# A change to a kernel

A Trainium2 kernel in Tile for eight cores. Each change is traced through the code before it is run; then its result is given, and at the end why.

## The inputs

From the reference program:

~~~python
D_MODEL = 1024
BATCH = 1
SEQ = 512
DEPTH = 2
N_MEM = 256
HEAD_DIM = 128
DN_HEADS = D_MODEL // HEAD_DIM
FOX_HEADS = D_MODEL // HEAD_DIM
MEM_HEADS = 4
MIX_WIDTH = D_MODEL
MEM_WIDTH = MEM_HEADS * HEAD_DIM
D_FF = 4 * D_MODEL
CONV_WIDTH = 4
CHUNK = 64
Q_BLOCK = 128
EPS = 1e-6
N_DN = (DEPTH + 1) // 2
N_FOX = DEPTH // 2
DN_IN = 4 * MIX_WIDTH + 2 * DN_HEADS + MEM_WIDTH
FOX_IN = 4 * MIX_WIDTH + FOX_HEADS + MEM_WIDTH
OUT_IN = MIX_WIDTH + MEM_WIDTH
kernel_name = "hybrid_deltanet_fox_memory_decoder"
_drawn_inputs = setup_float32
def setup_float32(seed: int = 0) -> dict:
    key = jax.random.key(0)
    ks = jax.random.split(key, 20)
    f32 = jnp.float32
    def dense(k, shape, fan_in):
        return jax.random.normal(k, shape, f32) * fan_in ** -0.5
    def gain(k, shape):
        return 1.0 + 0.02 * jax.random.normal(k, shape, f32)
    dt = jnp.exp(jax.random.uniform(ks[9], (N_DN, DN_HEADS), f32, math.log(1e-3), math.log(1e-1)))
    return {
        "x": jax.random.normal(ks[0], (BATCH, SEQ, D_MODEL), f32),
        "mem": jax.random.normal(ks[1], (BATCH, N_MEM, D_MODEL), f32),
        "mem_norm_w": gain(ks[2], (D_MODEL,)),
        "w_mem_kv": dense(ks[3], (D_MODEL, 2 * MEM_WIDTH), D_MODEL),
        "mem_k_norm_w": gain(ks[4], (HEAD_DIM,)),
        "norm1_w": gain(ks[5], (DEPTH, D_MODEL)),
        "dn_w_in": dense(ks[6], (N_DN, D_MODEL, DN_IN), D_MODEL),
        "dn_conv_w": dense(ks[7], (N_DN, CONV_WIDTH, 3 * MIX_WIDTH), CONV_WIDTH),
        "dn_a_log": jnp.log(jax.random.uniform(ks[8], (N_DN, DN_HEADS), f32, 1.0, 16.0)),
        "dn_dt_bias": dt + jnp.log(-jnp.expm1(-dt)),
        "dn_o_norm_w": gain(ks[10], (N_DN, HEAD_DIM)),
        "fox_w_in": dense(ks[11], (N_FOX, D_MODEL, FOX_IN), D_MODEL),
        "fox_f_bias": jax.random.uniform(ks[12], (N_FOX, FOX_HEADS), f32, 1.0, 4.0),
        "fox_q_norm_w": gain(ks[13], (N_FOX, HEAD_DIM)),
        "fox_k_norm_w": gain(ks[14], (N_FOX, HEAD_DIM)),
        "memq_norm_w": gain(ks[15], (DEPTH, HEAD_DIM)),
        "w_out": dense(ks[16], (DEPTH, OUT_IN, D_MODEL), OUT_IN),
        "norm2_w": gain(ks[17], (DEPTH, D_MODEL)),
        "w_mlp1": dense(ks[18], (DEPTH, D_MODEL, D_FF), D_MODEL),
        "w_mlp2": dense(ks[19], (DEPTH, D_FF, D_MODEL), D_FF),
    }
def setup_float32(seed=0):
    import zlib
    import numpy as np
    out = dict(_drawn_inputs(seed))
    spreads = {}
    factors = {'mem_norm_w': 8.0,
     'mem_k_norm_w': 8.0,
     'norm1_w': 3.099,
     'dn_o_norm_w': 5.026,
     'fox_q_norm_w': 8.0,
     'fox_k_norm_w': 8.0,
     'memq_norm_w': 8.0}
    for name, (base, spread) in spreads.items():
        noise = np.random.default_rng([zlib.crc32(name.encode()), seed]).standard_normal(out[name].shape)
        drawn = base * np.exp(spread * noise) if base else spread * noise
        out[name] = __import__('jax').numpy.asarray(drawn.astype(out[name].dtype))
    for name, factor in factors.items():
        out[name] = (out[name] * factor).astype(out[name].dtype)
    return out
def setup_inputs():
    return {k: jnp.asarray(v).astype(jnp.bfloat16) for k, v in setup_float32(0).items()}
~~~

## The kernel

This version passes the check below. Parts that the changes do not touch are left out, as marked.

~~~python
import numpy as np
import ml_dtypes
import concourse.bass as bass
from concourse import mybir
BF = mybir.dt.bfloat16
F32 = mybir.dt.float32
ALU = mybir.AluOpType
ACTF = mybir.ActivationFunctionType
AX = mybir.AxisListType
P = 128
T = 512
TB = 256
NB = T // TB
CB = TB // P
EPS = 1e-6
GROUP = [list(range(8))]
ALL = ("core_a", "core_b", "hbm")
LEVELS = (1, 2, 4, 8, 16, 32, 64)
def input_shard_spec():
    return {
        "w_out": (None, None, ALL),
        "w_mlp1": (None, None, ALL),
        "w_mlp2": (None, ALL, None),
        "norm2_w": (None, ALL),
        "dn_a_log": (None, ALL),
        "dn_dt_bias": (None, ALL),
        "fox_f_bias": (None, ALL),
    }
def _tables():
    idx = np.arange(P)
    eye = np.eye(P, dtype=np.float32)
    upper = (idx[:, None] <= idx[None, :]).astype(np.float32)
    neg = []
    for s in LEVELS:
        bi, bj = idx[:, None] // s, idx[None, :] // s
        neg.append(-((bi % 2 == 1) & (bj == bi - 1)).astype(np.float32))
    return np.concatenate([eye, upper, upper.T] + neg, axis=1).astype(ml_dtypes.bfloat16)
class Planner:
    LAT = 0.13
    def __init__(self):
        self.clock = {"V": 0.0, "S": 0.0, "G": 0.0, "PE": 0.0, "SP": 0.0}
        self.dma = 0.5
        self.ready = {}
        self.done = {}
        self.end = 0.0
        self.now = 0.0
    @staticmethod
    def is_ap(a):
        return hasattr(a, "tensor") and hasattr(a, "shape")
    @staticmethod
    def span(ap):
        try:
            dims = list(ap.ap)
            row = dims[0][0]
            lo = int(ap.offset) % row if row else int(ap.offset)
            return ap.tensor.name, lo, lo + 1 + sum(st * (n - 1) for st, n in dims[1:])
        except Exception:
            return ap.tensor.name, 0, 1 << 30
    def at(self, ap):
        name, lo, hi = self.span(ap)
        return max([t for (a, b), t in self.ready.get(name, {}).items() if a < hi and lo < b], default=0.0)
    def put(self, ap, t):
        name, lo, hi = self.span(ap)
        self.ready.setdefault(name, {})[lo, hi] = max(t, self.ready.get(name, {}).get((lo, hi), 0.0))
    def engine(self, eng, key):
        plan = self
        class Proxy:
            def __getattr__(self, name):
# ... lines 69 to 71 left out
                def call(*args, **kw):
                    plan.cur = None
                    plan.note(key, name, args, kw)
                    r = f(*args, **kw)
                    try:
# ... lines 77 to 83 left out
                    if fn in ('mm',): ln = fr.f_back.f_lineno; fn = fr.f_back.f_code.co_name
                    print('PLAN', nm, key, name, getattr(plan,'sid',-1), fn, ln, plan.cur)
                    return r
                return call
        return Proxy()
    def note(self, key, name, args, kw):
# ... lines 90 to 100 left out
        if name == "dma_start":
            nbytes = n * out.shape[0] * mybir.dt.size(out.dtype)
            run = out.shape[-1] * mybir.dt.size(out.dtype)
            self.dma = max(self.dma, 0.5) + nbytes / 345e3 * (2 if run < 512 else 1)
            for o in outs:
                self.put(o, self.dma + 1.7)
            return
        dep = max([self.at(a) for a in ins_] + [self.at(o) - 0.2 for o in outs] + [self.now])
        start = max(self.clock[key], dep)
        f32 = any(a.dtype == F32 for a in ins_)
# ... lines 111 to 126 left out
        self.end = max(self.end, end + self.LAT)
    def run(self, *streams):
        live = [dict(bias=b, gen=g, time=0.0, flag=None, i=i) for i, (b, g) in enumerate(streams)]
        while live:
            ready = [s for s in live if s["flag"] is None or s["flag"] in self.done]
            assert ready, [s["flag"] for s in live]
            for s in ready:
                if s["flag"] is not None:
                    s["time"], s["flag"] = max(s["time"], self.done[s["flag"]]), None
            s = min(ready, key=lambda s: (s["time"] + s["bias"], s["i"]))
            self.end = self.now = s["time"]
            self.sid = s['i']
            try:
                r = next(s["gen"])
            except StopIteration:
                live.remove(s)
                continue
            s["time"] = self.end
            if r is not None:
                if r[0] == "flag":
                    s["flag"] = r[1]
                elif r[0] == "tile":
                    s["time"] = max(s["time"], self.at(r[1]))
                elif r[0] == "at":
                    s["time"] = max(s["time"], r[1])
                elif r[0] == "bias":
                    s["bias"] = r[1]
def kernel(tc, ins, outs):
    nc = tc.nc
    out = outs[0]
    plan = Planner()
    V, S, G = plan.engine(nc.vector, "V"), plan.engine(nc.scalar, "S"), plan.engine(nc.gpsimd, "G")
    PE, SP = plan.engine(nc.tensor, "PE"), plan.engine(nc.sync, "SP")
# ... lines 160 to 165 left out
    with (
        tc.tile_pool(name="const", bufs=1) as const,
        tc.tile_pool(name="wts", bufs=1) as wts,
        tc.tile_pool(name="keep", bufs=1) as keep,
        tc.tile_pool(name="work", bufs=2) as work,
        tc.psum_pool(name="psum", bufs=8) as psum,
    ):
        def ps(shape, dtype=F32):
            return psum.tile(shape, dtype, name="ps", tag="ps")
        SHARED = {
# ... lines 176 to 182 left out
        def wk(shape, dtype, name, bufs=None):
            if name in SHARED:
                tag, bufs = SHARED[name]
                return work.tile(shape, dtype, name=name, tag=tag, bufs=bufs)
            if bufs is None:
                return work.tile(shape, dtype, name=name, tag=name)
            return work.tile(shape, dtype, name=name, tag=name, bufs=bufs)
        def mm(o, l, r, start, stop):
            return PE.matmul(o, l, r, start=start, stop=stop, skip_group_check=True)
        ones1 = const.tile([P, P], BF, name="ones1")
        V.memset(ones1[:], 1.0)
        warm = ps([P, P])
        for _ in range(30):
            mm(warm[:], ones1[:], ones1[:], True, True)
        xw = [keep.tile([P, 8, TB], BF, name=f"xw{b}", tag=f"ev2{b}") for b in range(NB)]
        S.preload_act_table_set("natural_log_exp_and_others")
        x2d = ins["x"][0]
        x_tm = wts.tile([P, 4, 1024], BF, name="x_tm", tag="w1_1")
        x_src = x2d.rearrange("(n p) d -> p n d", p=P)
        bft = const.tile([P, 10 * P], BF, name="bft")
        vecA = const.tile([8, P], BF, name="vecA")
        vecB = const.tile([32, P], BF, name="vecB")
        V.memset(vecB[:], 0.0)
        dn_w = wts.tile([P, 5, 8, P], BF, name="dn_w", tag="w2_1")
        fx_w = wts.tile([P, 8, 5 * P + 1], BF, name="fx_w")
# ... lines 208 to 210 left out
        def load_dn(j, eng):
            eng.dma_start(out=dn_w[:, j], in_=dsrc[:, :, bass.ds(hcol + j * 1024, P)])
        convr = const.tile([4, 3, P], BF, name="convr")
        t_x, t_w = {}, {}
        SP.dma_start(out=x_tm[:, 0, :], in_=x_src[:, 0, :])
        SP.dma_start(out=bft[:, 0:P], in_=bf_tab[:, 0:P])
        SP.dma_start(out=x_tm[:, 1, :], in_=x_src[:, 1, :])
        t_x[0] = plan.dma + 1.7
        SP.dma_start(out=vecA[:], in_=ins["norm1_w"][0, :].rearrange("(k p) -> k p", p=P))
        SP.dma_start(out=convr[:], in_=ins["dn_conv_w"][0].rearrange("t (j c) -> t j c", j=3)[:, :, bass.ds(hcol, P)])
        load_dn(1, SP)
        t_w[1] = plan.dma + 1.7
        for n in range(2, 4):
            SP.dma_start(out=x_tm[:, n, :], in_=x_src[:, n, :])
        t_x[1] = plan.dma + 1.7
        dn_ab = wts.tile([P, 8, 16], BF, name="dn_ab")
        SP.dma_start(out=dn_ab[:], in_=dsrc[:, :, 4096:4112])
        SP.dma_start(out=bft[:, P:], in_=bf_tab[:, P:])
        t_bft = plan.dma + 1.7
        load_dn(0, SP)
        t_w[0] = plan.dma + 1.7
        load_dn(2, SP)
        t_w[2] = plan.dma + 1.7
        load_dn(3, SP)
        t_w[3] = plan.dma + 1.7
        sc3 = const.tile([P, 3], BF, name="sc3")
        for j, nm in enumerate(("dn_a_log", "dn_dt_bias", "fox_f_bias")):
# ... lines 238 to 245 left out
        mem_tm = keep.tile([P, 2, 1024], BF, name="mem_tm", tag="part1")
        SP.dma_start(out=mem_tm[:], in_=ins["mem"][0].rearrange("(n p) d -> p n d", p=P))
        mw = wts.tile([P, 2, 8, P], BF, name="mw")
# ... lines 249 to 252 left out
        xres = keep.tile([P, 4, P], BF, name="xres")
        SP.dma_start(out=xres[:], in_=x_src[:, :, bass.ds(hcol, P)])
        wo, wom, w1, w2 = [], [], [], []
        def load_layer(l):
            a = wts.tile([P, 8, P], BF, name=f"wo{l}")
            b = wts.tile([P, 4, P], BF, name=f"wom{l}")
            SP.dma_start(out=a[:], in_=ins["w_out"][l, 0:1024, :].rearrange("(k p) c -> p k c", p=P))
            SP.dma_start(out=b[:], in_=ins["w_out"][l, 1024:1536, :].rearrange("(k p) c -> p k c", p=P))
            c = wts.tile([P, 8, 512], BF, name=f"w1_{l}", tag=f"w1_{l}")
            SP.dma_start(out=c[:], in_=ins["w_mlp1"][l].rearrange("(k p) c -> p k c", p=P))
            d = wts.tile([P, 4 + l, 1024], BF, name=f"w2_{l}", tag=f"w2_{l}")
            SP.dma_start(out=d[:, 0:4, :], in_=ins["w_mlp2"][l].rearrange("(k p) c -> p k c", p=P))
            wo.append(a), wom.append(b), w1.append(c), w2.append(d)
# ... lines 266 to 272 left out
        fpt = const.tile([P, 4, P], F32, name="fpt")
        identF, triF, cmask, cmaskT = (fpt[:, i, :] for i in range(4))
        id4 = const.tile([P, 4, P], BF, name="id4")
        ident4 = id4[:].rearrange("p a i -> p (a i)")
        def tables():
            V.tensor_copy(triF, maskU)
            V.tensor_scalar(cmaskT, maskU, 1.0, 1e30, op0=ALU.subtract, op1=ALU.mult)
            for i in range(4):
                G.tensor_copy(id4[:, i, :], ident)
            G.tensor_scalar(cmask, bft[:, 2 * P : 3 * P], 1.0, 1e30, op0=ALU.subtract, op1=ALU.mult)
        onesm = const.tile([P, P], BF, name="onesm")
        V.memset(onesm[:], 1.0 / 128)
        onef = const.tile([P, P], F32, name="onef")
        V.memset(onef[:], 1.0)
        onemf = const.tile([P, P], F32, name="onemf")
        V.memset(onemf[:], 1.0 / 128)
        vA = const.tile([P, 20], F32, name="vA")
        vB = const.tile([P, 32], F32, name="vB")
        def col(i, n=1):
            return vA[:, i : i + n] if i < 20 else vB[:, i - 20 : i - 20 + n]
        RS = float(P) ** -0.5
        fq_s = const.tile([P, 3], F32, name="fq_s")
        diag = const.tile([P, 12, P], BF, name="diag")
        def columns_a():
            vps = ps([P, 8], BF)
            PE.transpose(vps[:], vecA[:], ident[0:8, 0:8])
            V.tensor_copy(vA[:, 0:8], vps[:])
        def columns_c():
            vps = ps([P, 3, 4], BF)
            for j in range(3):
                PE.transpose(vps[:, j, :], convr[:, j, :], ident[0:4, 0:4])
            V.tensor_copy(vA[:, 8:20], vps[:].rearrange("p j t -> p (j t)"))
        def columns_b():
            vps = ps([P, 32], BF)
            PE.transpose(vps[:], vecB[:], ident[0:32, 0:32])
            V.tensor_copy(vB[:], vps[:])
            V.tensor_scalar(fq_s[:, 0:1], col(FQ), RS, None, op0=ALU.mult)
            V.tensor_scalar(fq_s[:, 1:3], col(MQ, 2), RS, None, op0=ALU.mult)
        def diagonals(j):
            for t in range(4):
                (V if j == 1 else G).tensor_scalar(diag[:, 4 * j + t, :], ident, col(CONV + 4 * j + t), None, op0=ALU.mult)
        eps_t = const.tile([P, 1], F32, name="eps_t")
        V.memset(eps_t[:], EPS)
        eps1 = eps_t[:, 0:1]
        ACT_E = mybir.EngineType.Activation
        def rsqrt(dst, src, bias=None, scale=1.0, power=-0.5):
            if bias is None:
                S.activation(dst, src, ACTF.Ln, scale=scale)
            else:
                S.activation(dst, src, ACTF.Ln, bias=bias, scale=scale)
            S.activation(dst, dst, ACTF.Exp, scale=power)
        def sumsq_bc(src_sq, ones, n=TB):
            o = ps([P, 512])
            mm(o[:, 0:n], ones[:], src_sq, True, True)
            return o
        def gather(name, dst, src, pat, kind):
            n = 1
            for d in list(dst.shape)[1:]:
                n *= d
            t = plan.at(src) + 0.95 + n * mybir.dt.size(dst.dtype) * 3.6e-4
            plan.put(dst, t)
            with tc.collective(replica_groups=GROUP, shared_outs=[dst], sems=1, stream=name) as cc:
                (recv,) = cc.sems
                inc = cc.remote_dma_broadcast_einops(dst, src, remote_sem=recv, **{kind: pat})
                cc.wait_inc(recv, inc, acquire=[dst])
        def bcast(cols, n):
            o = ps([P, n, P])
            for c in range(n):
                g = wk([P, P], F32, "gb", 4)
                V.tensor_scalar(g[:], onef[:], cols[:, c : c + 1], None, op0=ALU.mult)
                mm(o[:, c, :], g[:], identF, True, True)
            return o
        rs_tm = keep.tile([P, 4], F32, name="rs_tm")
        rs_bc = keep.tile([P, T], F32, name="rs_bc")
        def sumsq_rows(src, dst, eng):
            junk = wk([P, 1024], BF, "junk")
            if eng is S:
                S.activation(junk[:], src, ACTF.Square, accum_out=dst)
            else:
                V.scalar_tensor_tensor(junk[:], src, 1.0, src, op0=ALU.mult, op1=ALU.mult, accum_out=dst)
        def x_transpose(b):
            for kk in range(4):
                tp = ps([P, 2, TB], BF)
                for k in range(2):
                    for c in range(CB):
                        n = CB * b + c
                        PE.transpose(tp[:, k, c * P : (c + 1) * P], x_tm[:, n, (kk * 2 + k) * P : (kk * 2 + k + 1) * P], ident)
                if kk % 2:
                    for k in range(2):
                        S.mul(xw[b][:, kk * 2 + k, :], tp[:, k, :], col(N1 + kk * 2 + k))
                else:
                    V.tensor_tensor(xw[b][:, kk * 2 : kk * 2 + 2, :], tp[:], col(N1 + kk * 2, 2).to_broadcast([P, 2, TB]), ALU.mult)
                yield
        ss_x = keep.tile([P, 4], F32, name="ss_x")
        def x_sumsq(b):
            for c in range(CB):
                n = CB * b + c
                sumsq_rows(x_tm[:, n, :], ss_x[:, n : n + 1], S)
        def x_rstd(b):
            r = rs_tm[:, b * CB : (b + 1) * CB]
            rsqrt(r, ss_x[:, b * CB : (b + 1) * CB], eps1, 1.0 / 1024)
        def x_bcast(b):
            o = bcast(rs_tm[:, b * CB : (b + 1) * CB], CB)
            V.tensor_copy(rs_bc[:, b * TB : (b + 1) * TB], o[:].rearrange("p c i -> p (c i)"))
        def split_weights(w, off, name):
            w32 = keep.tile([P, 8, P], F32, name=name + "_32", tag="ev10" if name == "wq" else "ev11")
            lo = const.tile([P, 8, P], BF, name=name + "_lo")
            G.tensor_tensor(w32[:], w, col(off, 8).to_broadcast([P, 8, P]), ALU.mult)
            G.tensor_copy(w, w32[:])
            yield
            G.tensor_tensor(lo[:], w32[:], w, ALU.subtract)
            pairs[name] = (w, lo[:])
        pairs = {}
        def norm_split(dst_hi, dst_lo, raw, gain, n):
# ... lines 387 to 389 left out
            o = ps([P, 512])
            mm(o[:, 0:n], onemf[:], sq[:, 0:n], True, True)
            yield
            r = wk([P, 256], F32, "mr")
# ... lines 394 to 402 left out
        mk_h = keep.tile([P, 256], BF, name="mk_h")
        mk_l = keep.tile([P, 256], BF, name="mk_l")
        memv = keep.tile([P, 2, P], BF, name="memv")
        def mem_kv():
            mT = keep.tile([P, 8, 256], BF, name="mT", tag="part0")
# ... lines 408 to 424 left out
            S.copy(rmb[:], bc[:].rearrange("p c i -> p (c i)"))
            yield from split_weights(mw[:, 0], MEMN, "wk")
            G.tensor_tensor(wv, wv, col(MEMN, 8).to_broadcast([P, 8, P]), ALU.mult)
            yield
# ... lines 429 to 436 left out
            yield
            yield from norm_split(mk_h[:], mk_l[:], kr[:], col(MK), 256)
            for n in range(2):
                vp = ps([P, P])
# ... lines 441 to 444 left out
        def mem_attn(l, qp, rstd, dst, nb):
# ... lines 446 to 450 left out
            ql = wk([P, 256], BF, "mql", 1)
            yield from norm_split(qh[:, 0:w], ql[:, 0:w], qr[:, 0:w], fq_s[:, 1 + l : 2 + l], w)
            yield ("flag", "mem_kv")
            pT = wk([P, 2, 256], BF, "mpT", 1)
            for c in range(nb):
                sl = slice(c * P, (c + 1) * P)
                sp = ps([P, 256])
                mm(sp[:], qh[:, sl], mk_h[:], True, False)
                mm(sp[:], qh[:, sl], mk_l[:], False, False)
                mm(sp[:], ql[:, sl], mk_h[:], False, True)
                yield
                nmax = wk([P, 1], F32, "mnm")
                V.tensor_reduce(nmax[:], sp[:], axis=AX.X, op=ALU.max, negate=True)
                yield
                pe_ = wk([P, 256], BF, "mp")
                sm = wk([P, 1], F32, "msm")
                S.activation(pe_[:], sp[:], ACTF.Exp, bias=nmax[:], accum_out=sm[:])
                yield
                V.reciprocal(sm[:], sm[:])
# ... lines 470 to 482 left out
        cpre = keep.tile([P, 3, T + 4], BF, name="cpre")
        V.memset(cpre[:, :, 0:3], 0.0)
        qs_ = [None] * NB
        g_sb = keep.tile([P, 4], F32, name="g_sb")
        beta = keep.tile([P, 4], F32, name="beta")
        sc3f = const.tile([P, 3], F32, name="sc3f")
        negA = const.tile([P, 1], F32, name="negA")
        def softplus(dst, src, n, tag):
            ab = wk([P, n], F32, tag + "_ab")
            S.activation(ab[:], src, ACTF.Abs)
            e = wk([P, n], F32, tag + "_e")
            S.activation(e[:], ab[:], ACTF.Exp, scale=-1.0)
            S.activation(e[:], e[:], ACTF.Ln, bias=1.0)
            V.scalar_tensor_tensor(dst, src, 0.0, e[:], op0=ALU.max, op1=ALU.add)
        gcum = keep.tile([P, 4], F32, name="gcum")
        negegc = keep.tile([P, 4], F32, name="negegc")
        ab = keep.tile([P, 4, 2], F32, name="ab")
        def gates(b):
            bs = slice(b * CB, (b + 1) * CB)
            pp = ps([P, CB, 16])
            for c in range(CB):
                for k in range(8):
                    mm(pp[:, c, :], xw[b][:, k, c * P : (c + 1) * P], dn_ab[:, k, :], k == 0, k == 7)
            yield
            for c in range(CB):
                n = b * CB + c
                V.tensor_scalar(ab[:, n, :].rearrange("p (j o) -> p j o", o=1), pp[:, c, :].rearrange("p (j h) -> p j h", j=2)[:, :, bass.ds(pid, 1)],
                                rs_tm[:, n : n + 1], None, op0=ALU.mult)
            yield
            be, g = beta[:, bs], g_sb[:, bs]
            av = wk([P, CB], F32, "av")
            V.tensor_scalar(av[:], ab[:, bs, 0], sc3f[:, 1:2], None, op0=ALU.add)
            V.tensor_scalar(be, ab[:, bs, 1], -80.0, None, op0=ALU.max)
            yield
            S.activation(be, be, ACTF.Exp, scale=-1.0)
            softplus(g, av[:], CB, "sp0")
            yield
            V.tensor_scalar(g, g, negA[:], None, op0=ALU.mult)
            V.tensor_scalar(be, be, 1.0, None, op0=ALU.add)
            V.reciprocal(be, be)
            yield
            gps = ps([P, CB + 1, P])
            mm(gps[:, CB, 0:CB], triF, g, True, True)
            for c in range(CB):
                n = b * CB + c
                gb = wk([P, P], F32, "gb", 4)
                V.tensor_scalar(gb[:], onef[:], g_sb[:, n : n + 1], None, op0=ALU.mult)
                mm(gps[:, c, :], gb[:], triF, True, True)
            yield
            V.tensor_copy(gcum[:, bs], gps[:, CB, 0:CB])
            df = wk([P, CB, P], F32, "df")
            for c in range(CB):
                n = b * CB + c
                V.scalar_tensor_tensor(df[:, c, :], gps[:, c, :], gcum[:, n : n + 1], cmaskT, op0=ALU.subtract, op1=ALU.add)
            yield
            decm = wk([P, CB, P], BF, "decm")
            S.activation(decm[:], df[:], ACTF.Exp)
            eg = wk([P, CB, P], F32, "eg")
            S.activation(eg[:], gps[:, 0:CB, :], ACTF.Exp)
            dec = wk([P, CB, 1], F32, "dec")
            S.activation(dec[:], df[:, :, P - 1 : P], ACTF.Exp)
            S.activation(negegc[:, bs], gcum[:, bs], ACTF.Exp)
            V.tensor_scalar(negegc[:, bs], negegc[:, bs], -1.0, None, op0=ALU.mult)
            yield
            dmb = wk([P, CB, P], BF, "dmb")
            for c in range(CB):
                n = b * CB + c
                V.tensor_scalar(dmb[:, c, :], decm[:, c, :], beta[:, n : n + 1], None, op0=ALU.mult)
            gc[b] = (eg, dec, decm, dmb)
            done(("gates", b))
            yield
        gc = {}
        zg = {}
        qkv = {}
        silu = {}
        state = [None]
        mix0 = {}
        def done(flag):
            plan.done[flag] = max(plan.end, plan.now)
        def dn_proj(b, j):
            t0 = b * TB
            pp = ps([P, TB])
            for k in range(8):
                mm(pp[:], dn_w[:, j, k, :], xw[b][:, k, :], k == 0, k == 7)
            yield ("flag", ("rs", b))
            if j < 3:
                V.tensor_tensor(cpre[:, j, 3 + t0 : 3 + t0 + TB], pp[:], rs_bc[:, t0 : t0 + TB], ALU.mult)
                done(("cpre", b, j))
            else:
                vz = vzraw[b]
                V.tensor_tensor(vz[:, 1, :], pp[:], rs_bc[:, t0 : t0 + TB], ALU.mult)
        vzraw = {}
        def silu_exp(dst, y, t):
            V.tensor_scalar(t, y, -80.0, None, op0=ALU.max)
            yield
            S.activation(t, t, ACTF.Exp, scale=-1.0)
            yield
            S.activation(t, t, ACTF.Ln, bias=1.0)
            yield
            S.activation(t, t, ACTF.Exp, scale=-1.0)
            yield
            V.tensor_tensor(dst, y, t, ALU.mult)
        def conv(dst, b, j):
            t0 = b * TB
            for tap in range(4):
                mm(dst, diag[:, 4 * j + tap, :], cpre[:, j, t0 + tap : t0 + tap + TB], tap == 0, tap == 3)
        def vz_gen(b):
            vz = keep.tile([P, 4, TB], F32, name=f"vz{b}", tag=f"evx{b}")
            vzraw[b] = vz
            yield ("at", t_w[2])
            yield from dn_proj(b, 2)
            yield ("at", t_w[3])
            yield from dn_proj(b, 3)
            if b:
                yield ("flag", ("cpre", b - 1, 2))
            yield ("flag", ("diag", 2))
            cp = ps([P, TB])
            conv(cp[:], b, 2)
            yield
            V.tensor_copy(vz[:, 0, :], cp[:])
            yield
            s = keep.tile([P, 2, TB], BF, name=f"vzs{b}")
            t = wk([P, 2, TB], F32, f"rv{b}", 1)
            yield from silu_exp(s[:], vz[:, 0:2, :], t[:])
            silu[b, 2] = s[:, 0, :]
            zg[b] = s[:, 1, :]
            done(("vz", b))
            yield
        norm = {}
        kqt = {}
        def head_norm(b, j, scale):
            yield ("at", t_w[j])
            yield from dn_proj(b, j)
            if b:
                yield ("flag", ("cpre", b - 1, j))
            yield ("flag", ("diag", j))
            cp = ps([P, TB])
            conv(cp[:], b, j)
            yield
            if b not in kqt:
                kqt[b] = wk([P, 2, TB], F32, f"rv{b}", 1)
            t = kqt[b][:, j, :]
            o = keep.tile([P, TB], BF, name=f"hn{j}{b}")
            y = wk([P, TB], BF, f"silu{j}{b}", 1)
            yield from silu_exp(y[:], cp[:], t)
            yield
            sq = o
            V.tensor_tensor(sq[:], y[:], y[:], ALU.mult)
            yield
            ssp = ps([P, TB])
            mm(ssp[:], ones1[:], sq[:], True, True)
            yield
            rsqrt(t, ssp[:], eps1)
            yield
            V.scalar_tensor_tensor(o[:], y[:], scale, t, op0=ALU.mult, op1=ALU.mult)
            norm[b, j] = o
            done(("norm", b, j))
            yield
        def p0_gen(b):
            if b == 0:
                V.tensor_copy(identF, ident)
                columns_a()
            yield ("at", t_x[b])
            x_sumsq(b)
            x_rstd(b)
            done(("rstd0", b))
            yield from x_transpose(b)
            done(("x", b))
            yield ("flag", ("rs", b))
        def aux_gen():
            for b in range(NB):
                yield ("flag", ("rstd0", b))
                x_bcast(b)
                done(("rs", b))
                yield
                if b == 0:
                    columns_c()
                    diagonals(1)
                    done(("diag", 1))
                    yield ("at", t_w[1])
                    diagonals(0)
                    done(("diag", 0))
                    yield ("at", t_bft)
                    tables()
                    V.tensor_copy(sc3f[:], sc3[:])
                    S.activation(negA[:], sc3f[:, 0:1], ACTF.Exp)
                    V.tensor_scalar(negA[:], negA[:], -1.0, None, op0=ALU.mult)
                    done("tables")
                    yield
                    diagonals(2)
                    done(("diag", 2))
                    yield
        side = {}
        def q_gen(b):
            yield ("flag", ("x", b))
            yield from head_norm(b, 0, RS)
            yield ("flag", ("norm", b, 1))
            qn, kn = norm[b, 0], norm[b, 1]
            kq = ps([P, CB, P])
            tk = ps([P, CB, P], BF)
            for c in range(CB):
                sl = slice(c * P, (c + 1) * P)
                mm(kq[:, c, :], kn[:, sl], qn[:, sl], True, True)
                PE.transpose(tk[:, c, :], kn[:, sl], ident)
            yield ("flag", ("gates", b))
            eg, dec, decm = gc[b][0:3]
            vk = wk([P, CB, 2, P], BF, "vk")
            qkd = wk([P, CB, 2, P], BF, "qkd")
            qg = wk([P, TB], BF, "qg")
            V.tensor_tensor(qkd[:, :, 0, :], kq[:], decm[:], ALU.mult)
            yield
            for c in range(CB):
                n = b * CB + c
                S.mul(vk[:, c, 1, :], tk[:, c, :], negegc[:, n : n + 1])
                S.mul(qkd[:, c, 1, :], tk[:, c, :], dec[:, c, :])
            yield
            G.tensor_tensor(qg[:], qn[:], eg[:].rearrange("p c i -> p (c i)"), ALU.mult)
            side[b] = (vk, qkd, qg)
            done(("q", b))
            yield
            yield from vz_gen(b)
        def gates_gen(b):
            yield ("flag", ("x", b))
            yield ("flag", "tables")
            yield from gates(b)
        def dn_gen(b):
            kn = norm[b, 1]
            kk = ps([P, CB, P])
            for c in range(CB):
                sl = slice(c * P, (c + 1) * P)
                mm(kk[:, c, :], kn[:, sl], kn[:, sl], True, True)
            yield ("flag", ("gates", b))
            eg, dec, decm, dmb = gc[b]
            At = wk([P, CB, P], BF, "At")
            V.tensor_tensor(At[:], kk[:], dmb[:], ALU.mult)
            plan.end = plan.at(At[:])
            yield
            DE = ident4
            for li, lev in enumerate(LEVELS):
                final = li == len(LEVELS) - 1
                pa = ps([P, CB, P])
                for c in range(CB):
                    mm(pa[:, c, :], At[:, c, :], DE[:, c * P : (c + 1) * P], True, True)
                pb = ps([P, 2 * CB, P])
                if final:
                    mm(pb[:, CB:, :].rearrange("p a i -> p (a i)"), ident, DE[:, CB * P :], True, False)
                else:
                    mm(pb[:].rearrange("p a i -> p (a i)"), ident, DE, True, False)
                yield
                t1 = wk([P, CB, P], BF, "t1")
                neg = bft[:, (3 + li) * P : (4 + li) * P].rearrange("p (o i) -> p o i", o=1).to_broadcast([P, CB, P])
                V.tensor_tensor(t1[:], pa[:], neg, ALU.mult)
                yield
                if not final:
                    for c in range(CB):
                        mm(pb[:, c, :], DE[:, (CB + c) * P : (CB + c + 1) * P], t1[:, c, :], False, False)
                for c in range(CB):
                    mm(pb[:, CB + c, :], t1[:, c, :], DE[:, (CB + c) * P : (CB + c + 1) * P], False, True)
                yield
                de = wk([P, 2 * CB, P], BF, "de", 4)
                if not final:
                    S.copy(de[:, 0:CB, :], pb[:, 0:CB, :])
                (S.copy if b == 0 else V.tensor_copy)(de[:, CB:, :], pb[:, CB:, :])
                yield
                DE = de[:].rearrange("p a i -> p (a i)")
            yield ("flag", ("vz", b))
            vk, qkd, qg = side[b]
            tv = ps([P, CB, P], BF)
            for c in range(CB):
                PE.transpose(tv[:, c, :], silu[b, 2][:, c * P : (c + 1) * P], ident)
            yield
            S.copy(vk[:, :, 0, :], tv[:])
            yield
            up = ps([P, CB, 2, P])
            for c in range(CB):
                mm(up[:, c].rearrange("p a i -> p (a i)"), DE[:, (CB + c) * P : (CB + c + 1) * P],
                   vk[:, c].rearrange("p a i -> p (a i)"), True, True)
            yield
            uw = wk([P, CB, 2, P], BF, "uw")
            n = b * CB
            V.tensor_scalar(uw[:, 0], up[:, 0], beta[:, n : n + 1], None, op0=ALU.mult)
            S.mul(uw[:, 1], up[:, 1], beta[:, n + 1 : n + 2])
            yield
            pm = ps([P, CB, 2, P])
            for c in range(CB):
                mm(pm[:, c].rearrange("p a i -> p (a i)"), uw[:, c, 1, :], qkd[:, c].rearrange("p a i -> p (a i)"), True, True)
            yield
            pT = wk([P, CB, P], BF, "pT")
            mT = wk([P, CB, P], BF, "mTt")
            for c in range(CB):
                V.scalar_tensor_tensor(mT[:, c, :], ident, eg[:, c, P - 1 : P], pm[:, c, 1, :], op0=ALU.mult, op1=ALU.add)
            V.tensor_tensor(pT[:], pm[:, :, 0, :], qg[:].rearrange("p (c i) -> p c i", c=CB), ALU.add)
            yield
            if b:
                yield ("flag", ("scan", b - 1))
            op = ps([P, CB, P])
            for c in range(CB):
                first = state[0] is None
                if b * CB + c < 3:
                    sp = ps([P, P])
                    mm(sp[:], qkd[:, c, 1, :], uw[:, c, 0, :], True, first)
                    if not first:
                        mm(sp[:], mT[:, c, :], state[0][:], False, True)
                mm(op[:, c, :], uw[:, c, 0, :], qkd[:, c, 0, :], True, first)
                if not first:
                    mm(op[:, c, :], state[0][:], pT[:, c, :], False, True)
                if b * CB + c < 3:
                    st = wk([P, P], BF, "state")
                    S.copy(st[:], sp[:])
                    state[0] = st
                    yield
            done(("scan", b))
            yield
            osq = wk([P, 2, TB], BF, "osq")
            o_sb = osq[:, 1, :]
            V.tensor_copy(o_sb, op[:].rearrange("p c i -> p (c i)"))
            S.activation(osq[:, 0, :], op[:].rearrange("p c i -> p (c i)"), ACTF.Square)
            yield
            ssp = ps([P, 512])
            mm(ssp[:, 0:TB], onesm[:], osq[:, 0, :], True, True)
            yield
            V.scalar_tensor_tensor(o_sb, o_sb, col(ON), zg[b], op0=ALU.mult, op1=ALU.mult)
            ro = wk([P, 2, TB], F32, f"rv{b}", 1)
            rsqrt(ro[:, 0, :], ssp[:, 0:TB], eps1)
            yield
            mix = keep.tile([P, TB], BF, name=f"mix0_{b}")
            V.tensor_tensor(mix[:], o_sb, ro[:, 0, :], ALU.mult)
            send_mix(0, b, mix)
        ev_mem, ev_mix, ev_x1, ev_a2a, ev_x2 = {}, {}, {}, {}, {}
        x1f, x2f, ev_st, inv_bc, inv_tm, x1tm = {}, {}, {}, {}, {}, {}
        def mem_part0():
            yield from split_weights(dn_w[:, 4], N1, "wq")
            yield
            xq = keep.tile([P, 8, 256], BF, name="mxq", tag="part1")
            for b in range(NB):
                tp = ps([P, 8, P], BF)
                for k in range(8):
                    PE.transpose(tp[:, k, :], x_tm[:, bass.ds(half + b * CB, 1), k * P : (k + 1) * P], ident)
                yield
# ... lines 822 to 824 left out
            for i, w in enumerate(pairs["wq"]):
                for k in range(8):
                    mm(qp[:], w[:, k, :], xq[:, k, :], i + k == 0, i * k == 7)
                yield
            done("x_tm")
            mo = keep.tile([P, 256], BF, name="mo0")
            rstd = rs_bc[:].rearrange("p (b t) -> p b t", b=NB)[:, :, bass.ds(par, P)]
            yield from mem_attn(0, qp[:].rearrange("p (c i) -> p c i", c=2), rstd, mo[:], 2)
            e = keep.tile([P, 8, 2, P], BF, name="evm0")
            gather("mem0", e[:].rearrange("p r b i -> p r (b i)"), mo[:], "R p f -> S p R f", "repeat")
            for b in range(NB):
                ev_mem[0, b] = e[:, :, b, :]
            done("mem0")
            yield
        def mem_part1(b):
            yield ("flag", ("x2", b))
            yield ("tile", ev_x2[0, b][:])
            qp = ps([P, P])
            for k in range(8):
                mm(qp[:], fx_w[:, k, 0:P], ev_x2[0, b][:, k, bass.ds(par, P)], k == 0, k == 7)
            yield ("flag", ("rstd", b))
            mo = keep.tile([P, P], BF, name=f"mo1_{b}")
            yield from mem_attn(1, qp[:].rearrange("p (c i) -> p c i", c=1), rstd_bc[b][:, bass.ds(par, P)].rearrange("p (c i) -> p c i", c=1), mo[:], 1)
            e = keep.tile([P, 8, P], BF, name=f"evm1_{b}")
            gather(f"mem1{b}", e[:], mo[:], "R p f -> S p R f", "repeat")
            ev_mem[1, b] = e[:]
            done(("mem1", b))
            yield
        def send_mix(l, b, mix):
            e = keep.tile([P, 8, TB], BF, name=f"evx{l}_{b}", tag=f"evx{b}")
            gather(f"mix{l}{b}", e[:], mix[:], "R p f -> S p R f", "repeat")
            ev_mix[l, b] = e
        def send_stats(key, sq, b):
            pp = ps([P, CB])
            for c in range(CB):
                mm(pp[:, c : c + 1], sq[:, c * P : (c + 1) * P], ones1[:, 0:1], True, True)
            st = keep.tile([P, CB], F32, name=f"st_{key}_{b}")
            V.tensor_copy(st[:], pp[:])
            e = keep.tile([P, 8, CB], F32, name=f"evs_{key}_{b}")
            gather(f"st{key}{b}", e[:], st[:], "R p f -> S p R f", "repeat")
            ev_st[key, b] = e
        def mean_sq(key, b):
            ms = keep.tile([P, CB], F32, name=f"ms_{key}_{b}")
            V.tensor_reduce(ms[:], ev_st[key, b][:].rearrange("p r c -> p c r"), axis=AX.X, op=ALU.add)
            V.tensor_scalar(ms[:], ms[:], 1.0 / 1024, EPS, op0=ALU.mult, op1=ALU.add)
            return ms
        def out_proj(l, b):
# ... lines 872 to 884 left out
            x1 = keep.tile([P, TB], F32, name=f"x1_{l}_{b}")
            xb = keep.tile([P, TB], BF, name=f"x1b_{l}_{b}")
# ... lines 887 to 896 left out
            e = keep.tile([P, 8, TB], BF, name=f"ev1_{l}_{b}", tag=f"ev1{b}")
# ... lines 898 to 901 left out
        def mlp_scale(l, b):
            yield ("tile", ev_st[f"n2_{l}", b][:])
            ms = mean_sq(f"n2_{l}", b)
            inv = keep.tile([P, CB], F32, name=f"invt{l}_{b}")
            V.reciprocal(inv[:], ms[:])
            if l == 0:
                o = bcast(inv, CB)
                t = keep.tile([P, TB], F32, name=f"invb{l}_{b}", tag=f"invb{b}")
# ... lines 910 to 913 left out
            else:
                inv_tm[b] = inv
                o = ps([P, CB, P])
                for c in range(CB):
                    mm(o[:, c, :], x1f[l, b][:, c * P : (c + 1) * P], identF, True, True)
                t = keep.tile([P, CB, P], F32, name=f"x1tm{b}", tag=f"invb{b}")
                S.copy(t[:], o[:])
# ... lines 921 to 935 left out
        def mlp2(l, b):
            h = hid[l, b]
            part = keep.tile([P, 8, TB], BF, name=f"part{l}_{b}", tag=f"part{b}")
# ... lines 939 to 947 left out
            e = keep.tile([P, 8, TB], BF, name=f"eva{l}_{b}", tag=f"evx{b}")
            gather(f"a2a{l}{b}", e[:], part[:], "R p S f -> S p R f", "rearrange")
            ev_a2a[l, b] = e
        def reduce_mlp(l, b):
            e = ev_a2a[l, b]
            yield ("tile", e[:])
            if l == 0:
# ... lines 955 to 961 left out
                x2 = keep.tile([P, TB], F32, name=f"x2_{l}_{b}")
                V.tensor_tensor(x2[:], t, x1f[l, b][:], ALU.add)
                x2f[l, b] = x2
                xb = keep.tile([P, TB], BF, name=f"x2b_{l}_{b}")
# ... lines 966 to 968 left out
                e2 = keep.tile([P, 8, TB], BF, name=f"ev2_{l}_{b}", tag=f"ev2{b}")
                gather(f"x2{l}{b}", e2[:], xb[:], "R p f -> S p R f", "repeat")
                ev_x2[l, b] = e2
                done(("x2", b))
                yield
                send_stats("n1", sq, b)
            else:
                xo = keep.tile([P, CB, P], BF, name=f"xo_{b}")
# ... lines 977 to 981 left out
                e2 = keep.tile([P, CB, 8, P], BF, name=f"evo_{b}", tag=f"ev2{b}")
# ... lines 983 to 987 left out
        knT = keep.tile([P, T], BF, name="knT")
        vtm = keep.tile([P, 4, P], BF, name="vtm")
        negF = keep.tile([P, T], F32, name="negF")
        negFd = keep.tile([P, T], F32, name="negFd")
        fx = {}
        rstd_bc = {}
        def fox_proj(b):
# ... lines 995 to 1006 left out
            rts = keep.tile([P, CB], F32, name=f"fr_tm{b}")
            mse = keep.tile([P, CB], F32, name=f"fm_tm{b}")
# ... lines 1009 to 1019 left out
            ssp = ps([P, 2, TB])
            mm(ssp[:].rearrange("p j i -> p (j i)"), onesm[:], sq[:].rearrange("p j i -> p (j i)"), True, False)
            for c in range(CB):
                g = wk([P, P], F32, "gb", 4)
# ... lines 1024 to 1030 left out
            softplus(lf[:], fl[:], CB, "sp1")
            yield
            V.scalar_tensor_tensor(knT[:, b * TB : (b + 1) * TB], y[:, 1, :], col(FK), r[:, 1, :], op0=ALU.mult, op1=ALU.mult)
            qn = wk([P, TB], BF, "fqn")
            V.scalar_tensor_tensor(qn[:], y[:, 0, :], fq_s[:, 0:1], r[:, 0, :], op0=ALU.mult, op1=ALU.mult)
            fps = ps([P, CB, P])
            for c in range(CB):
                gb = wk([P, P], F32, "gb", 4)
                V.tensor_scalar(gb[:], onef[:], lf[:, c : c + 1], None, op0=ALU.mult)
                mm(fps[:, c, :], gb[:], triF, True, True)
            for c in range(CB):
                S.mul(vtm[:, b * CB + c, :], pv[:, c, 0:P], rts[:, c : c + 1])
            yield
            for c in range(CB):
                n = b * CB + c
                sl = slice(n * P, (n + 1) * P)
                if n == 0:
                    V.tensor_copy(negF[:, sl], fps[:, c, :])
                else:
                    V.tensor_scalar(negF[:, sl], fps[:, c, :], negF[:, n * P - 1 : n * P], None, op0=ALU.add)
                V.tensor_tensor(negFd[:, sl], negF[:, sl], cmask, ALU.add)
            fx[b] = qn
            done(("fx", b))
            yield
            o = bcast(rts, CB)
            t = keep.tile([P, TB], F32, name=f"frbc{b}")
            S.copy(t[:], o[:].rearrange("p c i -> p (c i)"))
            rstd_bc[b] = t
            done(("rstd", b))
            yield
        gate_sg = {}
        def gate_gen(b):
            yield ("flag", ("rstd", b))
            x2 = ev_x2[0, b]
            pg = ps([P, TB])
            for k in range(8):
                mm(pg[:], fx_w[:, k, 3 * P : 4 * P], x2[:, k, :], k == 0, k == 7)
            yield
            gt = wk([P, TB], F32, "gt")
            V.tensor_tensor(gt[:], pg[:], rstd_bc[b][:], ALU.mult)
            V.tensor_scalar(gt[:], gt[:], -80.0, None, op0=ALU.max)
            yield
            sg = wk([P, TB], F32, "sg")
            S.activation(sg[:], gt[:], ACTF.Exp, scale=-1.0)
            yield
            S.activation(sg[:], sg[:], ACTF.Ln, bias=1.0)
            yield
            S.activation(sg[:], sg[:], ACTF.Exp, scale=-1.0)
            gate_sg[b] = sg
            done(("gate", b))
            yield
        def fox_attn(b):
            qn = fx[b]
            nk = (b + 1) * CB
            pT = wk([P, 4, TB], BF, "fpT")
            sps = []
            for c in range(CB):
                w = (b * CB + c + 1) * P
                sp = ps([P, 512])
                mm(sp[:, 0:w], qn[:, c * P : (c + 1) * P], knT[:, 0:w], True, True)
                sps.append(sp)
            yield
            items = []
            for c in range(CB):
                n = b * CB + c
                w = (n + 1) * P
                ssb = wk([P, 512], F32, "ssb")
                mx = wk([P, 2], F32, "fmx")
                if n:
                    V.tensor_tensor_reduce(ssb[:, 0 : n * P], sps[c][:, 0 : n * P], negF[:, 0 : n * P], 1.0, -3e38, ALU.add, ALU.max, accum_out=mx[:, 0:1])
                V.tensor_tensor_reduce(ssb[:, n * P : w], sps[c][:, n * P : w], negFd[:, n * P : w], 1.0, mx[:, 0:1] if n else -3e38,
                                       ALU.add, ALU.max, accum_out=mx[:, 1:2])
                nmax = wk([P, 1], F32, "fnm")
                V.tensor_scalar(nmax[:], mx[:, 1:2], -1.0, None, op0=ALU.mult)
                yield
                pr = wk([P, 512], BF, "fp")
                sm = wk([P, 1], F32, "fsm")
                S.activation(pr[:, 0:w], ssb[:, 0:w], ACTF.Exp, bias=nmax[:], accum_out=sm[:])
                items.append((pr, sm))
            for c in range(CB):
                n = b * CB + c
                w = (n + 1) * P
                pr, sm = items[c]
                V.reciprocal(sm[:], sm[:])
                V.tensor_scalar(pr[:, 0:w], pr[:, 0:w], sm[:], None, op0=ALU.mult)
                yield
                tp = ps([P, 4, P], BF)
                for kt in range(n + 1):
                    PE.transpose(tp[:, kt, :], pr[:, kt * P : (kt + 1) * P], ident)
                yield
                (S.copy if c else V.tensor_copy)(pT[:, 0 : n + 1, c * P : (c + 1) * P], tp[:, 0 : n + 1, :])
            yield
            op = ps([P, TB])
            for kt in range(nk):
                lo = max(0, kt - b * CB) * P
                mm(op[:, lo:TB], vtm[:, kt, :], pT[:, kt, lo:TB], kt == 0, kt == nk - 1)
            yield ("flag", ("gate", b))
            mix = keep.tile([P, TB], BF, name=f"mix1_{b}")
            V.tensor_tensor(mix[:], op[:], gate_sg[b][:], ALU.mult)
            send_mix(1, b, mix)
        BIAS = -3.0
        def mlp(l, b):
            yield ("bias", BIAS)
            yield from mlp1(l, b)
            it = mlp2(l, b)
            for _ in range(4):
                next(it)
                yield
            yield from mlp_scale(l, b)
            yield from it
            yield ("bias", 0.0)
        def block(b):
            yield from p0_gen(b)
            yield from head_norm(b, 1, 1.0)
            yield from dn_gen(b)
            yield
            if b == 0:
                yield ("flag", "x_tm")
                load_late()
            for l in range(2):
                yield from out_proj(l, b)
                yield
                yield from mlp(l, b)
                yield from reduce_mlp(l, b)
                yield
                if l == 0:
                    yield from fox_proj(b)
                    yield from fox_attn(b)
                    yield
        def mem0_gen():
            yield ("at", 18.0)
            columns_b()
            done("cols")
            yield
            yield from mem_kv()
            done("mem_kv")
            yield from mem_part0()
        late = []
        def load_late():
            load_layer(1)
        with tc.manual_schedule(engines={ACT_E, mybir.EngineType.DVE, mybir.EngineType.PE}):
            plan.run((0.0, block(0)), (0.3, block(1)), (0.1, aux_gen()), (0.1, gates_gen(0)), (0.4, gates_gen(1)), (1.0, q_gen(0)), (1.3, q_gen(1)),
                     (1.6, mem0_gen()), (0.5, gate_gen(0)), (0.5, gate_gen(1)), (0.8, mem_part1(0)), (0.8, mem_part1(1)))
~~~

## The check

Each version is built for the chip and then run in the instruction-level simulator with its race detector on. The run must end, and the outputs must be finite and agree with the reference within bounds. A version can fail by a data race, a semaphore race, a deadlock, NaN or inf, wrong values, a read of memory that it has not written, or a refusal by the build. The simulator fills memory that was never written with NaN and refuses most reads of bytes that still belong to an earlier tile. Tile gives a tile its slot at its first write; tiles of one tag take their slots in the order in which the code first writes them, while other ready work may be reordered; a deadlock over slots is found when the kernel is built.

## Change 1, to the kernel above

~~~diff
--- before.py
+++ after.py
@@ -643,19 +643,20 @@
                 V.tensor_copy(identF, ident)
                 columns_a()
             yield ("at", t_x[b])
+            yield from x_transpose(b)
+            done(("x", b))
+            yield
+        def sum_gen(b):
+            yield ("at", t_x[b])
             x_sumsq(b)
             x_rstd(b)
-            done(("rstd0", b))
-            yield from x_transpose(b)
-            done(("x", b))
-            yield ("flag", ("rs", b))
+            yield
+            x_bcast(b)
+            done(("rs", b))
+            yield
         def aux_gen():
-            for b in range(NB):
-                yield ("flag", ("rstd0", b))
-                x_bcast(b)
-                done(("rs", b))
-                yield
-                if b == 0:
+                if True:
+                    yield ("at", 4.5)
                     columns_c()
                     diagonals(1)
                     done(("diag", 1))
@@ -703,6 +704,7 @@
             yield from vz_gen(b)
         def gates_gen(b):
             yield ("flag", ("x", b))
+            yield ("flag", ("rs", b))
             yield ("flag", "tables")
             yield from gates(b)
         def dn_gen(b):
@@ -1143,6 +1145,7 @@
             yield from p0_gen(b)
             yield from head_norm(b, 1, 1.0)
             yield from dn_gen(b)
+            yield ("bias", 0.0)
             yield
             if b == 0:
                 yield ("flag", "x_tm")
@@ -1157,6 +1160,9 @@
                     yield from fox_proj(b)
                     yield from fox_attn(b)
                     yield
+        def mem1_gen():
+            for b in range(NB):
+                yield from mem_part1(b)
         def mem0_gen():
             yield ("at", 18.0)
             columns_b()
@@ -1169,5 +1175,5 @@
         def load_late():
             load_layer(1)
         with tc.manual_schedule(engines={ACT_E, mybir.EngineType.DVE, mybir.EngineType.PE}):
-            plan.run((0.0, block(0)), (0.3, block(1)), (0.1, aux_gen()), (0.1, gates_gen(0)), (0.4, gates_gen(1)), (1.0, q_gen(0)), (1.3, q_gen(1)),
-                     (1.6, mem0_gen()), (0.5, gate_gen(0)), (0.5, gate_gen(1)), (0.8, mem_part1(0)), (0.8, mem_part1(1)))
+            plan.run((0.0, block(0)), (1.5, block(1)), (0.0, sum_gen(0)), (1.4, sum_gen(1)), (0.1, aux_gen()), (0.1, gates_gen(0)), (1.5, gates_gen(1)),
+                     (2.5, q_gen(0)), (3.0, q_gen(1)), (3.5, mem0_gen()), (0.5, gate_gen(0)), (0.5, gate_gen(1)), (0.8, mem1_gen()))
~~~

### Trace

1. The diff, in order.
   - `p0_gen`: `x_sumsq`, `x_rstd`, `done(("rstd0", b))` and the closing wait on `("rs", b)` leave. `x_transpose` stays (`xw`, tag `ps`).
   - `sum_gen(b)` is new. It writes `ss_x`, `rs_tm`, `rs_bc`, one `junk` per row block, two `gb` and one `ps` tile, then sets `("rs", b)`.
   - `aux_gen` loses its loop over b and starts at 4.5.
   - `gates_gen` gains a wait on `("rs", b)`.
   - `block` sets its bias to 0.0 after `dn_gen`.
   - `mem1_gen` runs `mem_part1(0)` and then `mem_part1(1)` in one stream.
   - `plan.run` gets new biases: block(1) 1.5, sum 0.0 and 1.4, gates 0.1 and 1.5, q 2.5 and 3.0, mem0 3.5.

   No shape, dtype, operand or arithmetic expression changes.

2. Flags. Does any waiter lose its setter? The only printed wait on `("rstd0", b)` was in `aux_gen`, and it leaves with the setter. `("rs", b)` is set by `sum_gen`, which waits only on a time. Its waiters are `dn_proj` (`yield ("flag", ("rs", b))`) and `gates_gen`. `("diag", 0..2)` and `"tables"` still come from `aux_gen`, whose waits are now all times. No flag cycle appears here.

3. First writes for `sum_gen(0)`. `bcast` reads `onef` (memset before `run`) and `identF`. `V.tensor_copy(identF, ident)` is in the first step of block(0). All streams start at time 0; block(0) has key 0.0 and index 0, so it runs before `sum_gen(0)`, which has key 0.0 and index 2. Block(0) then yields at `t_x[0]`. `vA[:, 0:8]` is written in the same step by `columns_a`, before `x_transpose` of either b. `eps1` and `ones1` are set earlier.

4. `gates(b)` reads `rs_tm[:, n : n + 1]`. It used to be covered because `x` was set after `x_rstd`. Now `x` may be set first. The added `yield ("flag", ("rs", b))` stands before `gates`, and `("rs", b)` follows `x_rstd` in the stream, so for b = 1 columns 2 and 3 are written first in code order. That dependency is closed.

5. `rs_bc` in `mem_part0` is read over both halves, with no flag in the printed lines. Bytes over 345e3 per microsecond, doubled for runs below 512 bytes, give `t_x[0]` ≈ 3.9, `t_w[1]` ≈ 5.5, `t_x[1]` ≈ 7.0, `t_bft` ≈ 8.0, `t_w[0]` ≈ 9.5, `t_w[2]` ≈ 11, `t_w[3]` ≈ 12.6. `sum_gen(1)` wakes at key 7.0 + 1.4 = 8.4 and has one intermediate yield. `mem0_gen` wakes at 18.0 + 3.5 = 21.5 and runs `mem_kv` first. `rs_bc` columns 256 to 511 are therefore written well before, in code order.

6. `vB` is the less obvious moved write. `vA` holds 8 `norm1_w` columns and 12 convolution columns, so `col(ON)` is in `vB`, written by `columns_b` in `mem0_gen`. Its key moves from 19.6 to 21.5. Can block(0) reach `V.scalar_tensor_tensor(o_sb, o_sb, col(ON), ...)` first? `head_norm(0, 1)` starts about 5.5 and its chain of projection, convolution, three ScalarE passes and normalisation takes roughly 6 µs. `gates(0)` can start only after `tables`, not before 8, and runs several dependent steps. Seven levels of four dependent steps at about 0.4 µs add about 11 µs, so the inverse ends near 24. The `vz` wait and ten further steps put the read near 28 or later. The wait on `vz` also depends on `q_gen(0)`, whose bias rises to 2.5, so the read moves later too. The margin is several microseconds, an estimate because the cost lines in `note` are left out.

7. `aux_gen` at 4.5: `columns_c` writes `vA[:, 8:20]` before `diagonals(1)`, and `diagonals(0)` follows. Each `conv` waits for `("diag", j)`. The inputs `convr` and `ident` come by DMA, whose data dependency is tracked from the tiles. `tables` still precedes `"tables"`, and `ident4` is read in `dn_gen` only after `("gates", b)`. This one holds.

8. Small rotating tags under the larger bias. Block(0) may now advance about 1.5 µs while block(1) is parked between its `t1` write and its matmul. `t1` has 2 slots: block(1) holds one, while block(0)'s `t1` is consumed before its next is written. `de` has 4: each block's old tile is consumed before its new one is written, 1 + 1 = 2. `At`, `uw`, `pT`, `vk`, `qkd` have 2 slots and, in `q_gen` and `dn_gen`, one tile per b. `rv{b}` has one slot, but its uses chain: `kqt[b]`, then `vz_gen` after both norms, then `ro` after `vz`. No crossing is found for slots taken as they come free.

9. PSUM slots: 8 tiles of tag `ps`. Could parked streams hold all? `dn_proj` may hold one `pp` waiting for `rs`; `sum_gen` needs one tile to release it. At that time the holders are at most block and q for one or two b, about four, plus transposes that are consumed within their step. Later, `q_gen` holds `kq` and `tk` until `gates`, and `dn_gen` holds `kk`. Two blocks give 6 if both wait, and `gates(1)` needs its `pp` and then `gps`, one live at a time once `ab` is read. That is 7. `q_gen(0)` starts its projection no earlier than `t_w[0]` ≈ 9.5 and reaches `kq` several microseconds later, so the full set is perhaps not held together. In the level loop two blocks hold 4, with mem0 and `q_gen(1)` adding up to about 3. Exceeding 8 would also need the reader to sit behind the blocked matmul to form a cycle. The exact interleaving rests on partly unseen cost lines; the printed counts show no certain cycle.

10. Banks: does a parked accumulation share a bank? The Trainium skill's PSUM page says `first_mm` clears the written-bits of the whole 2 KiB bank over the written quadrants. Two live `ps` tiles occupy different banks, and the matmul order inside each tile is unchanged, so parking `pp` or `pb` does not expose its bits.

11. `mem1_gen`: `mem_part1(0)` needs x2 and rstd of block(0) and `mem_kv`, none of which depends on mem1. Then b = 1 follows. The one-slot `mql` and `mpT` now have one user at a time. `evo_{b}` reuses `ev2{b}` after layer 1, while mem1 reads `ev_x2[0, b]` earlier; the wait inside `out_proj` is left out. Gathers mem10 and mem11 keep the same order on every core.

12. Shared storage. `load_late` still follows `"x_tm"`, set after the `x_tm` and `dn_w[:, 4]` reads. A later `dn_w` read by `q_gen(1)` only holds back the `w2_1` load, which that stream does not need. `mT` and `wq_32` precede block(0)'s `part0` and `ev10` users through the same flag.

13. Weighing: arithmetic is untouched and every moved producer keeps a flag or a wide time margin. The riskiest new access is `rs_tm` in `gates`, closed by the added `("rs", b)` wait. The leftover risk is a PSUM slot cycle from the new interleaving, which no printed line establishes. The forecast is a pass.

Verdict before the run: it passes the check (chance of passing: 75 in 100).

### Result

The version passed the check.

## Why change 1 passed

A near version deadlocked:

~~~text
concourse.bass_interp.DeadlockException: Deadlock detected!
Tile mq_raw_1836 (needed by I-1837, InstTensorTensor from kernel.py::75) is waiting for a slot of tag 'mq_raw' (without tag= or offset=, a tile's tag is its name) of pool 'work' (bufs=1); all of that tag's slots are held by mq_raw_1776.
If the tiles on a line above must be live at the same time, raise bufs= for their tag or give some of them another tag.
Core 0, ins I-1846, InstCustomDveAnt from kernel.py::75 deadlocked waiting for instruction I-1837, InstTensorTensor from kernel.py::75 to start in instruction I-1846
[cut]
~~~

From that version to this one:

~~~diff
--- before.py
+++ after.py
@@ -1161,4 +1161,7 @@
                     yield from fox_attn(b)
                     yield
+        def mem1_gen():
+            for b in range(NB):
+                yield from mem_part1(b)
         def mem0_gen():
             yield ("at", 18.0)
@@ -1174,3 +1177,3 @@
         with tc.manual_schedule(engines={ACT_E, mybir.EngineType.DVE, mybir.EngineType.PE}):
             plan.run((0.0, block(0)), (1.5, block(1)), (0.0, sum_gen(0)), (1.4, sum_gen(1)), (0.1, aux_gen()), (0.1, gates_gen(0)), (1.5, gates_gen(1)),
-                     (2.5, q_gen(0)), (3.0, q_gen(1)), (3.5, mem0_gen()), (0.5, gate_gen(0)), (0.5, gate_gen(1)), (0.8, mem_part1(0)), (0.8, mem_part1(1)))
+                     (2.5, q_gen(0)), (3.0, q_gen(1)), (3.5, mem0_gen()), (0.5, gate_gen(0)), (0.5, gate_gen(1)), (0.8, mem1_gen()))
~~~

The easiest place to break is the work pool's single-slot tags inside `mem_attn`. The near version's message names one: tag `mq_raw`, `bufs=1`, all slots held by mq_raw_1776 while mq_raw_1836 waits for one. That version ran `mem_part1(0)` and `mem_part1(1)` as two streams of equal bias 0.8. Each calls `mem_attn(1, ...)`, so their steps could alternate. Likely the second call's first write of its `mq_raw` was put in an in-order engine queue ahead of an instruction that the first tile's release needed; the message shows an instruction stuck behind I-1837, but the printed part does not close the cycle.

This version replaces both streams by one:

`for b in range(NB): yield from mem_part1(b)`

Now every instruction of the b = 0 call, its last read of `mq_raw` included, is written before the first instruction of b = 1. A wait for the slot then points only backwards in code order. The same holds for `mql` and `mpT`, whose printed allocations also say 1. The call in `mem_part0` precedes them in practice: `mem_part1(b)` needs `("x2", b)`, which is set after `out_proj(0, b)`, where the `mem0` gather is presumably used; those lines are left out.

The rule, one slot serves one live tile in code order, comes from the message and the stated slot rule.

On a chip. No chip run of this version is shown, and a pass in the simulator leaves that open.

The trace in hindsight. The forecast was right. Step 11 decides it: one stream gives `mql` and `mpT` one user at a time between the two `mem_part1` calls; it did not name `mq_raw`, whose allocation is left out.

The count in step 9 is incomplete. Its 6 is right, because `kq`, `tk` and `kk` are three tiles for each b. Its 7 adds one tile for `gates(1)`, whose `gps` is taken after `pp` is read, and none for `gates(0)`, which is also unfinished if both blocks wait. With that tile the count is 8, the number of slots.

Steps 5, 6, 8 and 9 rest on estimated times, with cost lines of `note` left out; step 11 leaves the wait in `out_proj` open. The pass settles the doubts on slots, on `vB` before `col(ON)` and on `ev2{b}` for this build and simulator run.

To carry over. When a change re-times or merges generator streams in a manually scheduled Tile kernel, list each one-slot tag and check that no two streams, each with a tile of its own in that tag, can both be between its first write and last read.
